# A change to a kernel

A Trainium2 kernel in raw Bass. Each change is traced through the code before it is run; then its result is given, and at the end why.

## The inputs

From the reference program:

~~~python
D_MODEL = 1024
BATCH = 1
SEQ = 512
DEPTH = 1
DEC_BATCH = 8
DEC_SEQ = 1
PAST_LEN = 4096
PAGE_SIZE = 128
W_SCONV = D_MODEL
K_SCONV = 3
W_CCONV = D_MODEL
K_CCONV = 31
D_IN_ALL = 3 * W_SCONV + 2 * W_CCONV + 2 * D_MODEL
N_EXPERTS = 64
TOP_K = 8
N_GROUPS = 8
TOPK_GROUPS = 4
D_EXPERT = D_MODEL // 4
D_SHARED = D_EXPERT
ROUTED_SCALE = 2.5
RMS_EPS = 1e-6
LN_EPS = 1e-5
kernel_name = "hybrid_gconv_conformer_moe_step"
_drawn_inputs = setup_inputs
def setup_inputs(seed: int = 0) -> dict:
    key = jax.random.key(seed)
    ks = list(jax.random.split(key, 40))
    nrm = lambda k, shape, s: jax.random.normal(k, shape, jnp.float32) * s
    L, D, E, F = DEPTH, D_MODEL, N_EXPERTS, D_EXPERT
    return {
        'x_prompt': nrm(ks[0], (BATCH, SEQ, D), 1.0),
        'x_sample': nrm(ks[1], (DEC_BATCH, DEC_SEQ, D), 1.0),
        'state_sconv': nrm(ks[2], (L, DEC_BATCH, K_SCONV - 1, W_SCONV), 1.0),
        'state_cconv': nrm(ks[3], (L, DEC_BATCH, K_CCONV - 1, W_CCONV), 0.5),
        'c_prompt': nrm(ks[4], (BATCH, D), 1.0),
        'c_sample': nrm(ks[5], (DEC_BATCH, D), 1.0),
        'w_ada': nrm(ks[6], (L, D, 6 * D), 0.5 * D ** -0.5),
        'b_ada': nrm(ks[7], (L, 6 * D), 0.02),
        'g_pre1': 1.0 + nrm(ks[8], (L, D), 0.02),
        'g_post1': 1.0 + nrm(ks[9], (L, D), 0.02),
        'g_pre2': 1.0 + nrm(ks[10], (L, D), 0.02),
        'g_post2': 1.0 + nrm(ks[11], (L, D), 0.02),
        'w_in': nrm(ks[12], (L, D, D_IN_ALL), D ** -0.5),
        'w_sconv': nrm(ks[13], (L, K_SCONV, W_SCONV), K_SCONV ** -0.5),
        'w_out_a': nrm(ks[14], (L, W_SCONV, D), W_SCONV ** -0.5),
        'w_cconv': nrm(ks[15], (L, K_CCONV, W_CCONV), K_CCONV ** -0.5),
        'b_cconv': nrm(ks[16], (L, W_CCONV), 0.02),
        'ln_g': 1.0 + nrm(ks[17], (L, W_CCONV), 0.02),
        'ln_b': nrm(ks[18], (L, W_CCONV), 0.02),
        'w_out_b': nrm(ks[19], (L, W_CCONV, D), W_CCONV ** -0.5),
        'b_out_b': nrm(ks[20], (L, D), 0.02),
        'w_o': nrm(ks[21], (L, D, D), D ** -0.5),
        'w_router': nrm(ks[22], (L, D, E), D ** -0.5),
        'e_bias': nrm(ks[23], (L, E), 0.01),
        'w1': nrm(ks[24], (L, E, D, F), D ** -0.5),
        'w3': nrm(ks[25], (L, E, D, F), D ** -0.5),
        'w2': nrm(ks[26], (L, E, F, D), F ** -0.5),
        'ws1': nrm(ks[27], (L, D, D_SHARED), D ** -0.5),
        'ws3': nrm(ks[28], (L, D, D_SHARED), D ** -0.5),
        'ws2': nrm(ks[29], (L, D_SHARED, D), D_SHARED ** -0.5),
    }
def setup_inputs(seed=0):
    import zlib
    import numpy as np
    out = dict(_drawn_inputs(seed))
    spreads = {}
    factors = {'g_post1': 3.122, 'g_post2': 8.0, 'ln_g': 5.758}
    for name, (base, spread) in spreads.items():
        noise = np.random.default_rng([zlib.crc32(name.encode()), seed]).standard_normal(out[name].shape)
        drawn = base * np.exp(spread * noise) if base else spread * noise
        out[name] = __import__('jax').numpy.asarray(drawn.astype(out[name].dtype))
    for name, factor in factors.items():
        out[name] = (out[name] * factor).astype(out[name].dtype)
    return out
~~~

## The kernel

This version passes the check below. Parts that the changes do not touch are left out, as marked.

~~~python
from contextlib import ExitStack
import concourse.bass as bass
from concourse import mybir
F32 = mybir.dt.float32
F32R = mybir.dt.float32r
F16 = mybir.dt.float16
I32 = mybir.dt.int32
U32 = mybir.dt.uint32
ALU = mybir.AluOpType
ACT = mybir.ActivationFunctionType
AX = mybir.AxisListType
ds = bass.ds
P = 128
RMS_EPS = 1e-6
LN_EPS = 1e-5
ROUTED_SCALE = 2.5
NEG = -1e30
def build_program(
    nc, x_prompt, x_sample, state_sconv, state_cconv, c_prompt, c_sample,
    w_ada, b_ada, g_pre1, g_post1, g_pre2, g_post2, w_in, w_sconv, w_out_a,
    w_cconv, b_cconv, ln_g, ln_b, w_out_b, b_out_b, w_o, w_router, e_bias,
    w1, w3, w2, ws1, ws3, ws2,
    y_prompt, y_sample, new_sconv_p, new_sconv_s, new_cconv_p, new_cconv_s,
):
    D = x_prompt.shape[2]
    NP = x_prompt.shape[1]
    NS = x_sample.shape[0]
    T = NP + NS
    HT = T // 2
    C = D // P
    KS, KC = w_sconv.shape[1], w_cconv.shape[1]
    E, FE = w1.shape[1], w1.shape[3]
    TT = (T + P - 1) // P
    LAST = T - (TT - 1) * P
    TOPK, NG, TOPG = 8, 8, 4
    EG = E // NG
    NSEQ = NS + 1
    STRIP = P // 2
    STRIPS = (T * TOPK + E * (STRIP - 1)) // STRIP
    STEPS = (STRIPS + 3) // 4 * 2
    JOBS = STEPS + 2
    FT = FE // P
    assert T % 2 == 0 and FT == 2 and C == 8 and LAST == NS and E == 64 and NP % P == 0
    h2_rows = nc.dram_tensor("h2_rows", (T, D), F32, kind="Internal").ap()
    y_rows = nc.dram_tensor("y_rows", (T * TOPK, D), F32, kind="Internal").ap()
    g2_rows = nc.dram_tensor("g2_rows", (NSEQ, D), F32, kind="Internal").ap()
    x1_dram = nc.dram_tensor("x1_dram", (T, D), F32, kind="Internal").ap()
    ctx = ExitStack()
    with ctx:
        def sb(name, shape, dt=F32):
            return ctx.enter_context(nc.sbuf_tensor(name, shape, dt))
        def sem(name):
            return ctx.enter_context(nc.semaphore(name))
        SLOT = 6144
        RING = 4
        R = C * T
        UNIT = C * P
        RAW0, SPLIT0, ROWS0 = 3 * R, 3 * R + 5 * UNIT, 3 * R + 9 * UNIT
        def parts(*sizes):
            with ExitStack() as inner:
                return [inner.enter_context(nc.sbuf_tensor(f"{n}", [P, size], dt)) for n, size, dt in sizes]
        DEEP = RING + 2
# ... lines 63 to 70 left out
        def tiles(t):
            return t[:, :].rearrange("p (c t) -> p c t", c=C)
# ... lines 73 to 80 left out
        NU = 7
# ... lines 82 to 85 left out
        def region(n):
            return act5[:, n * R:(n + 1) * R].rearrange("p (c t) -> p c t", c=C)
# ... lines 88 to 106 left out
        RE = TT * E
        def rt(n):
            return xflat[:, n * RE:(n + 1) * RE].rearrange("p (i e) -> p i e", i=TT)
# ... lines 110 to 123 left out
        def slot_part(s_, a, n):
            if s_ < RING:
                return ring[:, s_, a:a + n]
            a += (s_ - RING) * SLOT + 2 * R
            return act5[:, a:a + n]
        def blocks(t):
            return t.rearrange("p (b d) -> p b d", b=4)
        YF = 4 * D
# ... lines 132 to 138 left out
        ident = sb("ident", [P, P])
# ... lines 140 to 143 left out
        CG = 4
        fold = sb("fold", [P, NSEQ])
        eps = sb("eps", [P, 2])
        NV = 512
# ... lines 148 to 156 left out
        def cbuf(n):
            return conv[:, sum(wide_n[:n]):sum(wide_n[:n + 1])]
# ... lines 159 to 161 left out
        spread = conv[:, D:D + 4 * P]
# ... lines 163 to 170 left out
        NA, NB = TOPK * P // 2, TOPK * JOBS
# ... lines 172 to 192 left out
        def s8(n):
            return sm[:, n, :].rearrange("p (i k) -> p i k", k=8)
# ... lines 195 to 198 left out
        first_at, steps_of, used_by, half_of, few = (table[:, n, :] for n in range(5))
        gidx = sb("gidx", [P, 6], I32)
        sidx = sb("sidx", [P, 6], I32)
        red = sb("red", [P, 4])
# ... lines 203 to 210 left out
        ps = ctx.enter_context(nc.psum_tensor("ps", [P, 8, 512], F32))
        V_ADA, V_PRE1, V_POST1, V_PRE2, V_SC, V_BC, V_LG, V_LB, V_OB = 0, 48, 56, 64, 72, 96, 104, 112, 120
        V_WC, V_SA, V_POST2 = 128, 376, 504
        consts = sem("consts")
        crow_in, vrow_in, x_in, st_in, late_in = (sem(n) for n in ("crow_in", "vrow_in", "x_in", "st_in", "late_in"))
        out_done = sem("out_done")
        w_big = [sem(f"w_big_{s}") for s in range(DEEP)]
        w2_in = [sem(f"w2_in_{s}") for s in range(DEEP)]
        spill = sem("spill")
        w_late = sem("w_late")
        w_raw = [sem(f"w_raw_{s}") for s in range(NU)]
        items_used = sem("items_used")
        dve_step = sem("dve_step")
        pool_step = sem("pool_step")
        names = ("w_hi w_lo ada_row arow_done ada_T h_dve va_hi_act va_lo_pool h_lo_dve cv_lo_dve m_lo_dve sg_done ain_done acs_done abs_done glu_done ada2_done u_done v_done va_done "
                 "pa_chain pool_chain "
                 "vecs_pe vecs_act cT_pe cT_act xT_pe xT_act xs_pe xs_act xsq_act xstat_pe xrt_act stB_pe stB_act csilu_act "
                 "s1_dve xn_dve h_act h_s_dve tails_pe tailrows_act p2_dve "
                 "mean_pe cen_dve lrt_act ln_dve s_act x1_dve x1n_dve h2_act h2_s_dve logits_pe "
                 "lt_act score0_dve score_s_act mask_dve rank_pe idx_dve table_dve late_chain t_dve "
                 "g_done m_done m_chain t_cp stat_mm sqd idx_ab idx_mm hx_T hx_done "
                 "m_hi_dve gp_pe gm_dve early_dve early_pe x1t_T x1t_done x1t_dve h2_dve oneE_dve token_act turn_pool sh_mm sh_ev sh_act "
                 "exT xe_act xe_dve ex1 ex3 ex_sil ex_mul exA ea_act "
                 "ex_y ex_yd gcopy scopy passed yb_free es_dve es_pe "
                 "yacc fin_sq fin_rt fin_out").split()
        S = {n: sem(n) for n in names}
        rows_out = [sem(f"rows_out{b}") for b in range(2)]
        xg_in = sem("xg_in")
        y_out = [sem(f"y_out{b}") for b in range(2)]
        y_first_in = sem("y_first_in")
        y_last_in = [sem(f"y_last_in{b}") for b in range(TT - 1)]
        order = tuple(range(TT))
        tile_out = [sem(f"tile_out{b}") for b in range(3)]
        g2_out, g2_in = sem("g2_out"), sem("g2_in")
        bank_of = (6, 0, 2, 4, 6)
        smp_in = sem("smp_in")
        LA = 7
        def flat(ap):
            return ap.rearrange("p c t -> p (c t)")
        half = [(0, HT), (HT, T)]
        block = ctx.enter_context(nc.Block())
        @block.sync
        def _(sp):
            def w_src(t, col, n):
                return t[0, :, col:col + n].rearrange("(k p) n -> p k n", p=P)
# ... lines 256 to 259 left out
            def passed():
                sp.sem_inc(S["passed"], 1)
            with sp.Fori(0, C // 2) as it:
                def ada_chunk(s):
                    chunk = sp.snap(it * 1024 + (s * 512 + 2 * D), min_val=2 * D, max_val=6 * D - 512)
                    sp.wait_ge(S["ada_row"], it * 2 + (s + 4))
                    passed()
                    sp.dma_start(ada_w[2], w_ada[0, :, ds(chunk, 512)].rearrange("(k p) n -> p k n", p=P)
                                 ).then_inc(w_late, 16)
# ... lines 269 to 291 left out
            def up_weights(e, slot):
                for w_, m in ((w1, 0), (w3, 1)):
                    sp.dma_start(w13[slot][:, m],
                                 w_[0, ds(e, 1), :, :].rearrange("a (p k) n -> p (a k n)", p=P)).then_inc(w_big[slot], 16)
            def down_weights(e, slot):
                sp.dma_start(w2raw[slot],
                             w2[0, ds(e, 1), :, :].rearrange("a (k p) n -> p (a k) n", p=P)).then_inc(w2_in[slot], 16)
# ... lines 299 to 309 left out
            sp.wait_ge(rows_out[1], 16 * 2)
            sp.wait_ge(S["sh_mm"], 2 * FT)
            up_weights(5, 0)
            down_weights(5, 0)
            sp.wait_ge(S["table_dve"], 1)
            def refill(e, before, u):
                slot = (u + 1) % DEEP
                steps = sp.value_load(used_by[0:1, ds(before, 1)], min_val=1, max_val=STEPS)
                sp.wait_ge(S["ex3"], steps)
                passed()
                up_weights(e, slot)
                sp.wait_ge(S["ex_y"], steps + 1)
                passed()
                down_weights(e, slot)
# ... lines 324 to 327 left out
                refill(E // DEEP * DEEP + u, E // DEEP * DEEP + (u - DEEP), u)
            def slot_free(e):
                steps = sp.value_load(used_by[0:1, e:e + 1], min_val=1, max_val=STEPS)
                sp.wait_ge(S["ex_y"], steps + 1)
                passed()
            def x1_back(i):
                n = P if i < TT - 1 else LAST
                sp.dma_start(x1b[i][0:n, :], x1_dram[i * P:i * P + n, :]).then_inc(spill, 16)
            def tile_rows(dst, i, h, landed):
                at = i * P * TOPK + h * P * TOPK // 2
                sp.dma_start(dst[i], y_rows[at:at + P * TOPK // 2, :].rearrange("(b p) d -> p b d", p=P)).then_inc(landed, 16)
            sp.wait_ge(spill, 16 * TT)
            slot_free(E - 6)
            sp.dma_start(ws2_back, w_src(ws2, 0, D)).then_inc(w_late, 16)
            slot_free(E - 5)
            x1_back(0)
            x1_back(1)
            sp.wait_ge(S["late_chain"], LA * TT)
            sp.wait_ge(S["early_dve"], 2)
            def rows_there(n):
                passes_gone = sp.value_load(few[0:1, 4 + n:5 + n], min_val=4, max_val=STEPS + 3)
                sp.wait_ge(S["yb_free"], passes_gone)
                passed()
            rows_there(0)
            for i in range(3):
                tile_rows(y_first, i, 1, y_first_in)
            slot_free(E - 4)
            x1_back(2)
            x1_back(3)
            tile_rows(y_first, 3, 1, y_first_in)
            slot_free(E - 3)
            x1_back(TT - 1)
            sp.wait_ge(g2_out, 16)
            sp.dma_start(G2, g2_rows[0:1, :].to_broadcast([P, D])).then_inc(g2_in, 16)
            rows_there(1)
            tile_rows(y_last, 0, 0, y_last_in[0])
            slot_free(E - 2)
# ... lines 365 to 370 left out
            rows_there(4)
            sp.wait_ge(S["early_pe"], 1)
            tile_rows(y_last, 3, 0, y_last_in[3])
            rows_there(TT)
# ... lines 375 to 384 left out
        def _(pool):
            n_step = [0]
            def link(ins):
                n_step[0] += 1
                ins.then_inc(pool_step, 1)
                pool.wait_ge(pool_step, n_step[0])
# ... lines 391 to 396 left out
            pool.sem_inc(S["yb_free"], 3)
# ... lines 398 to 426 left out
            for dst, pattern, base in ((kv[:, 0:TT - 1, :], [[half_rows, TT - 1], [half_rows, 2], [1, 4]], -half_rows),
# ... lines 428 to 430 left out
                link(pool.tensor_copy(dst, ioti[:, 0:n].rearrange("p (i k) -> p i k", k=TOPK) if base < 0 else ioti[:, 0:n]))
            pool.tensor_scalar(valid[:, :], tokp1[:, :], T + 0.5, None, ALU.is_lt).then_inc(consts, 1)
            pool.wait_ge(S["vecs_act"], 1)
            def split_lo(n, raw_slot, b):
                pool.wait_ge(S["w_hi"], n + 1)
                pool.tensor_tensor(wsplit[:, b, 1], raw[raw_slot], wsplit[:, b, 0], ALU.subtract).then_inc(S["w_lo"], 1)
            def gated(j):
                pool.wait_ge(S["v_done"], j + 2)
                pool.wait_ge(S["abs_done"], j + 2)
                pool.tensor_tensor(va[:, ds(j, 1), :].rearrange("p a t -> p (a t)"), vv, abs_, ALU.mult).then_inc(S["va_done"], 1)
            def va_rest(c):
                pool.wait_ge(S["va_hi_act"], c + 1)
                pool.tensor_tensor(va_lo[:, c, :], va[:, c, :], va_hi[:, c, :], ALU.subtract).then_inc(S["va_lo_pool"], 1)
# ... lines 444 to 472 left out
            def shared_gated(f):
                pool.wait_ge(S["sh_ev"], 2 * f + 2)
                pool.tensor_tensor(scr[:, 2 + f, :], sg[:, :], rs[:, :], ALU.mult).then_inc(S["sh_act"], 1)
            def turn(i):
                pool.wait_ge(S["oneE_dve"], i + 1)
                pool.tensor_tensor(oneB[:, i, :, 1, :], oneEs[i % 2], kv[:, i, :].unsqueeze(2).to_broadcast([P, TOPK, JOBS]), ALU.mult
                                   ).then_inc(S["turn_pool"], 1)
            for i in range(3):
                turn(i)
# ... lines 482 to 490 left out
            def wait_here():
                pool.sem_inc(S["passed"], 1)
            def gather(p, u):
                pool.tensor_copy(gidx[:, u:u + 1], idxT[:, ds(p, 1)]).then_inc(S["gcopy"], 1)
                pool.wait_ge(S["gcopy"], p + 1)
                wait_here()
                pool.indirect_dma_start(out=xg, out_offset=None, in_=h2_rows,
                                        in_offset=bass.IndirectOffsetOnAxis(ap=gidx[:, u:u + 1], axis=0),
                                        bounds_check=last_row, oob_is_err=False).then_inc(xg_in, 16)
            def scatter(p, u):
                pool.wait_ge(S["ex_yd"], p + 3)
                pool.tensor_copy(sidx[:, u:u + 1], rowT[:, ds(p, 1)]).then_inc(S["scopy"], 1)
                pool.wait_ge(S["scopy"], p + 1)
                wait_here()
                pool.indirect_dma_start(out=y_rows, out_offset=bass.IndirectOffsetOnAxis(ap=sidx[:, u:u + 1], axis=0),
                                        in_=yb[:, u, :], in_offset=None,
                                        bounds_check=last_y, oob_is_err=False).then_inc(y_out[u], 16)
            def rows_gone(u, gone):
                pool.wait_ge(y_out[u], gone)
                pool.sem_inc(S["yb_free"], 1)
            def step(it, u, gone, first=False):
                p = it * 2 + u
                pool.wait_ge(S["exT"], p * 2 + 2)
                gather(p + 1, 1 - u)
                if not first or it > 0:
                    scatter(p - 2, u)
                if not first or p > 2:
                    rows_gone(1 - u, gone + 16 * u)
# ... lines 519 to 550 left out
            pool.sem_inc(S["yb_free"], 1)
        @block.scalar
        def _(act):
            def mark(ins, name):
                ins.then_inc(S[name], 1)
# ... lines 556 to 596 left out
            def split_hi(raw_slot, b, loads):
                act.wait_ge(w_raw[raw_slot], loads)
                act.activation(wsplit[:, b, 0], raw[raw_slot], ACT.Copy).then_inc(S["w_hi"], 1)
# ... lines 600 to 611 left out
            def va_split(c):
                act.wait_ge(S["va_done"], c + 2)
                act.activation(va_hi[:, c, :], va[:, c, :], ACT.Copy).then_inc(S["va_hi_act"], 1)
            def taken(dst, func, bank, done):
                for h, (a, b) in enumerate(half):
                    ins = act.activation(dst(a, b), ps[:, bank + h, 0:HT], func)
                ins.then_inc(S[done], 1)
            def ada_rows(row, before):
                act.wait_ge(S["ada_row"], row)
                act.wait_ge(S["ada_T"], before)
                act.activation(arow[:, 0:512], ps[:, 4, :], ACT.Copy).then_inc(S["arow_done"], 1)
# ... lines 623 to 657 left out
            def preload(func):
                act.activation(red[:, 3:4], eps[:, 0:1], func)
            def next_unit(n):
                k = n - 56 + 2
                act.wait_ge(items_used, n + 1)
                split_hi(k % 4, n % 2, 16 * (8 + k // 4 + 1))
            def square(c):
                if c >= 4:
                    act.wait_ge(S["stat_mm"], c - 3)
                act.activation(scr[:, c % 4, :], cv[:, c, :], ACT.Square).then_inc(S["sqd"], 1)
            def silu(j):
                act.wait_ge(S["ln_dve"], j + 1)
                for dst in (s_hi, cv):
                    ins = act.activation(dst[:, j, :], cv[:, j, :], ACT.Silu, bias=vecs[:, V_LB + j:V_LB + j + 1],
                                         scale=vecs[:, V_LG + j:V_LG + j + 1])
                mark(ins, "s_act")
# ... lines 674 to 731 left out
            def x1_rows(i):
                n, b = (P if i < TT - 1 else LAST), (0, 2, 6, 0, 2)[i]
                act.wait_ge(S["x1t_T"], i + 1)
                act.activation(x1tok[0:n, i, :], ps[0:n, b:b + 2, :].rearrange("p b n -> p (b n)"), ACT.Copy).then_inc(S["x1t_done"], 1)
                act.wait_ge(S["x1t_done"], i + 1)
                act.dma_start(x1_dram[i * P:i * P + n, :], x1tok[0:n, i, :]).then_inc(spill, 16)
            for i in range(3):
# ... lines 739 to 751 left out
            for i in range(3, TT):
                n = P if i < TT - 1 else LAST
                act.wait_ge(S["x1t_dve"], i - 2)
                act.dma_start(x1_dram[i * P:i * P + n, :], x1tok[0:n, i, :]).then_inc(spill, 16)
            def h2_rows_out(i):
                n = P if i < TT - 1 else LAST
                act.wait_ge(S["hx_T"], i + 1)
                if i >= 2:
                    act.wait_ge(rows_out[i % 2], 16 * (i // 2))
                act.activation(hx[0:n, i % 2, :], ps[0:n, 4:6, :].rearrange("p b n -> p (b n)"), ACT.Copy).then_inc(S["hx_done"], 1)
                act.wait_ge(S["hx_done"], i + 1)
                act.dma_start(h2_rows[i * P:i * P + n, :], hx[0:n, i % 2, :]).then_inc(rows_out[i % 2], 16)
            def shared_gate(f):
                act.wait_ge(S["sh_mm"], 2 * f + 1)
                if f == 1:
                    act.wait_ge(S["sh_act"], 1)
                for h, (a, b) in enumerate(half):
                    ins = act.activation(sg[:, a:b], ps[:, h, 0:HT], ACT.Silu)
                ins.then_inc(S["sh_ev"], 1)
            def shared_value(f):
                act.wait_ge(S["sh_mm"], 2 * f + 2)
                for h, (a, b) in enumerate(half):
                    ins = act.activation(rs[:, a:b], ps[:, 2 + h, 0:HT], ACT.Copy)
                ins.then_inc(S["sh_ev"], 1)
            h2_rows_out(0)
            h2_rows_out(1)
# ... lines 778 to 780 left out
            def token(i):
                act.wait_ge(S["oneE_dve"], i + 1)
                act.activation(oneB[:, i, :, 0, :], oneEs[i % 2], ACT.Copy, scale=tokp1[:, i:i + 1]).then_inc(S["token_act"], 1)
            token(0)
            shared_value(0)
# ... lines 786 to 791 left out
            def first_rows(done):
                act.wait_ge(S["exT"], done)
                act.activation(flat(xe[:, 0:4, :]), ps[:, 0, :], ACT.Copy).then_inc(S["xe_act"], 1)
            def evict(p, u):
                act.wait_ge(S["ex_y"], p + 1)
                act.wait_ge(S["yb_free"], p + 1)
                act.activation(yb[:, 1 - u, :], ps[:, 4:6, :].rearrange("p b n -> p (b n)"), ACT.Copy).then_inc(S["ex_yd"], 1)
            first_rows(1)
            act.wait_ge(S["sh_act"], 2)
            act.wait_ge(S["table_dve"], 1)
            pairs = act.value_load(few[0:1, 0:1], min_val=E // 4, max_val=STEPS // 2)
            odd = act.value_load(few[0:1, 3:4], min_val=0, max_val=1)
            def one_pass(p, u):
                evict(p, u)
                act.wait_ge(S["ex1"], p + 1)
                act.activation(esil, ps[:, 2, 0:256], ACT.Silu).then_inc(S["ex_sil"], 1)
                for f in range(FT):
                    act.wait_ge(S["exA"], p * 2 + (f + 1))
                    act.activation(eactT[:, f, :], ps[:, 6 + f, 0:P], ACT.Copy).then_inc(S["ea_act"], 1)
                first_rows(p * 2 + 3)
# ... lines 812 to 830 left out
        def _(dve):
            counts = {}
            def link(ins, name=None, wait=True):
                key = name or "dve_step"
                counts[key] = counts.get(key, 0) + 1
                ins.then_inc(S[name] if name else dve_step, 1)
                if wait:
                    dve.wait_ge(S[name] if name else dve_step, counts[key])
            tt, ts, stt = dve.tensor_tensor, dve.tensor_scalar, dve.scalar_tensor_tensor
            def bc(ap, n):
                return ap.unsqueeze(len(ap.shape)).to_broadcast(list(ap.shape) + [n])
            dve.wait_ge(consts, 12)
            link(dve.tensor_reduce(m4[:, :], ident[:, :].rearrange("p (m k) -> p k m", k=4), AX.X, ALU.add), wait=False)
            link(dve.tensor_reduce(bm[:, :], ident[:, :].rearrange("p (m k) -> p m k", k=4), AX.X, ALU.add))
            link(dve.tensor_reduce(bms[:, :], bm[:, 0:2 * NS].rearrange("p (h t) -> p t h", h=2), AX.X, ALU.add), wait=False)
# ... lines 846 to 869 left out
            KA = 42
# ... lines 871 to 874 left out
                    def chain(ins):
                        n[0] += 1
                        ins.then_inc(S["pa_chain"], 1)
                        if n[0] > 1:
                            dve.wait_ge(S["pa_chain"], j * KA + (n[0] - 1))
                    def at(ap3):
                        return ap3.rearrange("p a n -> p (a n)")
# ... lines 882 to 926 left out
            dve.wait_ge(S["ada2_done"], C // 2 + 1)
            tt(ada[:, 5], ada[:, 5], bc(vecs[:, V_POST2:V_POST2 + C], NSEQ), ALU.mult).then_inc(S["p2_dve"], 1)
            def merge_a(j):
                dve.wait_ge(items_used, 57 + j)
                for h, (a, b) in enumerate(half):
                    ins = tt(mT[:, j, a:b], mT[:, j, a:b], ps[:, 2 * (j % 2) + h, 0:HT], ALU.mult)
                ins.then_inc(S["m_done"], 1)
            def cv_rest(c):
                dve.wait_ge(S["s_act"], c + 1)
                tt(cv_lo[:, c, :], cv[:, c, :], s_hi[:, c, :], ALU.subtract).then_inc(S["cv_lo_dve"], 1)
# ... lines 937 to 956 left out
            with dve.Fori(0, 2) as it:
                for jj in range(4):
# ... lines 959 to 965 left out
                    dve.wait_ge(S["m_chain"], j * 2 + 6)
                    tt(hj, mj, gj, ALU.add).then_inc(S["m_hi_dve"], 1)
                    tt(mj, mj, gj, ALU.add).then_inc(S["m_done"], 1)
                    dve.wait_ge(S["m_done"], j + 10)
                    tt(m_lo[:, ds(j, 1), :].rearrange("p a t -> p (a t)"), mj, hj, ALU.subtract).then_inc(S["m_lo_dve"], 1)
            dve.wait_ge(S["tailrows_act"], 1)
            tt(fold2, ident[:, 0:E], ident[:, E:2 * E], ALU.add).then_inc(S["p2_dve"], 1)
            link(tt(ada[:, 2], ada[:, 2], bc(vecs[:, V_POST1:V_POST1 + C], NSEQ), ALU.mult))
            link(stt(out=s1[:, :, :], in0=ada[:, 4], scalar=1.0, in1=bc(vecs[:, V_PRE2:V_PRE2 + C], NSEQ),
# ... lines 975 to 994 left out
            for c in range(C - 2, C):
                ts(hT[:, c, 0:NP], hT[:, c, 0:NP], s1[:, c, 0:1], ada[:, 3, c, 0:1], ALU.mult, ALU.add).then_inc(S["h2_dve"], 1)
            for i in range(3, TT):
                n, b = (P if i < TT - 1 else LAST), (0, 2, 6, 0, 2)[i]
                dve.wait_ge(S["x1t_T"], i + 1)
                dve.tensor_copy(x1tok[0:n, i, :], ps[0:n, b:b + 2, :].rearrange("p b n -> p (b n)")).then_inc(S["x1t_dve"], 1)
            dve.wait_ge(S["x1t_T"], TT)
            link(dve.memset(score[:, TT - 1, :], 0.5), "score0_dve")
            strips, incl, base1, one64, below = (e64[:, n, :] for n in range(5))
# ... lines 1004 to 1035 left out
            def each(ap):
                return ap.unsqueeze(1).to_broadcast([P, TT, E])
# ... lines 1038 to 1054 left out
            for i in range(TT):
                if i >= 2:
                    dve.wait_ge(S["token_act"], i - 1)
                    dve.wait_ge(S["turn_pool"], i - 1)
                tt(oneEs[i % 2], iot[:, 0:JOBS].unsqueeze(1).to_broadcast([P, TOPK, JOBS]), bc(gi[:, i, :], JOBS), ALU.is_equal).then_inc(S["oneE_dve"], 1)
                tt(oneA[:, i], iot[:, :].unsqueeze(1).to_broadcast([P, TOPK, P]), bc(g8[:, i, :], P), ALU.is_equal).then_inc(S["idx_ab"], 1)
            link(ts(below, incl, 1.0 / STRIP, slotid[:, 0:1], ALU.mult, ALU.is_le))
            link(dve.tensor_reduce(last_of[:, 0:1], val8[:, :, 4], AX.X, ALU.max), wait=False)
# ... lines 1063 to 1068 left out
            link(ts(unused, ps[:, 7, 0:JOBS], 0.5, 1e6, ALU.is_lt, ALU.mult), wait=False)
            link(ts(half_of, incl[0:1, :], 1.0 / STRIP, None, ALU.mult), wait=False)
            link(ts(used_by, incl[0:1, :], 1.0 / STRIP, 1.0, ALU.mult, ALU.add), wait=False)
            link(ts(few, incl[0:1, E - 1:E].to_broadcast([1, E]), 1.0 / STRIP, 1.0, ALU.mult, ALU.add))
            link(ts(half_of, half_of, 1, None, ALU.logical_shift_right), wait=False)
            link(ts(used_by, used_by, 1, None, ALU.logical_shift_right), wait=False)
            link(ts(few, few, 1, None, ALU.logical_shift_right))
            link(ts(few[:, 0:2], few[:, 0:2], 1, None, ALU.logical_shift_right))
            link(ts(few[:, 3:4], few[:, 3:4], 1, None, ALU.bitwise_and), wait=False)
            link(ts(few[:, 1:2], few[:, 1:2], -2.0, None, ALU.add), wait=False)
            link(dve.tensor_copy(steps_of[:, 0:1], half_of[:, 0:1]), wait=False)
            link(tt(steps_of[:, 1:E - 1], half_of[:, 1:E - 1], half_of[:, 0:E - 2], ALU.subtract), wait=False)
            link(tt(steps_of[:, E - 1:E], few[:, 2:3], half_of[:, E - 2:E - 1], ALU.subtract), wait=False)
            link(stt(out=unused, in0=ps[:, 7, 0:JOBS], scalar=float(TOPK // 2), in1=unused, op0=ALU.mult, op1=ALU.add))
            link(stt(out=rowT[:, :], in0=ps[:, 7, JOBS:2 * JOBS], scalar=float(P * TOPK // 2 - TOPK // 2), in1=unused, op0=ALU.add, op1=ALU.add), wait=False)
            dve.wait_ge(S["es_pe"], 1)
            turn_of, beyond = strip_i[0:1, :], below[0:1, :]
            first = ps[0:1, 6, 3 * P:4 * P].rearrange("a (p two) -> a p two", two=2)[:, :, 0]
            link(ts(turn_of, first, 1.0, 43.0, ALU.add, ALU.mult))
            link(ts(turn_of, turn_of, 8, None, ALU.logical_shift_right))
            link(stt(out=beyond, in0=turn_of, scalar=-float(DEEP), in1=first, op0=ALU.mult, op1=ALU.add))
            link(ts(one64[0:1, :], beyond, RING - 1.5, 2.0 * R, ALU.is_gt, ALU.mult))
            link(ts(beyond, beyond, 1.0, float(SLOT), ALU.add, ALU.mult))
            link(tt(first_at, beyond, one64[0:1, :], ALU.add), "table_dve")
            link(dve.tensor_reduce(red[0:1 + TT, 2:3], ps[0:1 + TT, 6, 0:P], AX.X, ALU.max), "early_dve", wait=False)
            dve.wait_ge(S["es_pe"], 2)
            last_pass = few[:, 4:5 + TT]
            link(ts(last_pass, ps[0:1, 6, P:P + 1 + TT], 4.0 * P - 1.0, None, ALU.add))
            link(ts(last_pass, last_pass, 7, None, ALU.logical_shift_right), wait=False)
            link(dve.tensor_copy(spread.rearrange("p (c k) -> p c k", k=4), bc(ident[:, :], 4)), "early_dve")
            tile_no = dve.alloc_register("tile_no")
            dve.reg_mov(tile_no, 0)
            def token_tile(i, u):
                n = [(0, 3)[u]]
                eight = wsum[:, 1, :]
                def chain(ins, wait=True):
                    n[0] += 1
                    ins.then_inc(S["late_chain"], 1)
                    if wait:
                        dve.wait_ge(S["late_chain"], i * LA + n[0])
                def at(ap):
                    return ap[:, ds(i, 1), :].rearrange("p a n -> p (a n)")
                def of_all(ap):
                    return at(ap).unsqueeze(1).to_broadcast([P, TOPK, E])
                if u > 0:
                    dve.wait_ge(S["late_chain"], i * LA + n[0])
                if u == 0:
                    chain(tt(eq, of_all(place_of), bc(at(val8), E), ALU.is_equal))
                    chain(tt(eqm, eq, of_all(score), ALU.mult))
                    chain(dve.tensor_reduce(eight, eqm, AX.X, ALU.add), wait=False)
                else:
                    chain(dve.tensor_reduce(wsum[:, 0, 0:1], eight, AX.X, ALU.add))
                    chain(dve.reciprocal(wsum[:, 0, 1:2], wsum[:, 0, 0:1]))
                    chain(tt(eight, eight, wsum[:, 0, 1:2].to_broadcast([P, TOPK]), ALU.mult))
                    chain(ts(at(gates), eight, ROUTED_SCALE, None, ALU.mult), wait=False)
            def second_rows(done):
                dve.wait_ge(S["exT"], done)
                dve.tensor_copy(flat(xe[:, 4:8, :]), ps[:, 1, :]).then_inc(S["xe_dve"], 1)
            second_rows(2)
            pairs = dve.value_load(few[0:1, 0:1], min_val=E // 4, max_val=STEPS // 2)
            odd = dve.value_load(few[0:1, 3:4], min_val=0, max_val=1)
            def one_pass(p):
                dve.wait_ge(S["ex_sil"], p + 1)
                dve.wait_ge(S["ex3"], p + 1)
                for f in range(FT):
                    cols = slice(f * P, (f + 1) * P)
                    tt(eact[:, cols], esil[:, cols], ps[:, 3, cols], ALU.mult).then_inc(S["ex_mul"], 1)
                second_rows(p * 2 + 4)
            with dve.Fori(0, pairs) as it:
                for u in range(2):
                    p = it * 2 + u
                    with dve.If(it < TT):
                        tile = dve.snap(tile_no, min_val=0, max_val=TT - 1)
                        token_tile(tile, u)
                        if u:
                            dve.reg_add(tile_no, tile_no, 1)
                    one_pass(p)
            with dve.If(odd > 0):
                one_pass(pairs * 2)
                dve.sem_inc(S["passed"], 1)
            dve.wait_ge(S["gp_pe"], 1)
            link(tt(gpart, ps[:, 3, 0:P].rearrange("p (n k) -> p n k", k=4), m4[:, :].unsqueeze(1).to_broadcast([P, P // 4, 4]), ALU.mult))
            link(dve.tensor_reduce(gcol, gpart, AX.X, ALU.add))
            link(tt(gmat.rearrange("p b i h m -> p (b i h) m"), bc(gcol, P // 4), bm[:, :].unsqueeze(1).to_broadcast([P, P // 4, P // 4]), ALU.mult), "gm_dve", wait=False)
            link(tt(gpart_s, ps[0:NS * TOPK, 2, 0:4], m4[0:NS * TOPK, :], ALU.mult))
            link(dve.tensor_reduce(gcol_s, gpart_s, AX.X, ALU.add))
# ... lines 1155 to 1171 left out
        def _(pe):
            def mark(ins, name):
                ins.then_inc(S[name], 1)
# ... lines 1175 to 1191 left out
            def stat(bank, src, c):
                for h, (a, b) in enumerate(half):
                    ins = mm(ps[:, bank + h, 0:HT], avg[:, :], src[:, a:b], start=(c == 0), stop=(c == C - 1))
                return ins
# ... lines 1196 to 1199 left out
            def conditioning(w, bank):
                for k in range(C):
                    at = k % CG * (P // CG)
                    ins = mm(ps[at:at + P // CG, bank, :], scT[:, k, :], w[:, k, :], start=(k < CG), stop=(k >= C - CG))
                ins.then_inc(S["ada_row"], 1)
# ... lines 1205 to 1231 left out
            def product(bank, w, src):
                for h, (a, b) in enumerate(half):
                    for k in range(C):
                        ins = mm(ps[:, bank + h, 0:HT], w[:, k, :], src[:, k, a:b], start=(k == 0), stop=(k == C - 1))
                return ins
            def split_product(n, b, bank, hi, lo):
                pe.wait_ge(S["w_lo"], n + NU + 1)
                for h, (p, q) in enumerate(half):
                    for k in range(C):
                        mm(ps[:, bank + h, 0:HT], wsplit[:, b, 0, k, :], hi[:, k, p:q], start=(k == 0), stop=False)
                        mm(ps[:, bank + h, 0:HT], wsplit[:, b, 0, k, :], lo[:, k, p:q], start=False, stop=False)
                        ins = mm(ps[:, bank + h, 0:HT], wsplit[:, b, 1, k, :], hi[:, k, p:q], start=False, stop=(k == C - 1))
                ins.then_inc(items_used, 1)
            def first_product(n, b, bank, hi, lo, hi_done, lo_done, apart=0):
                pe.wait_ge(S["w_lo"], n + NU + 1)
                def high(k):
                    pe.wait_ge(S[hi_done], k + 1)
                    for a in range(2):
                        for h, (p, q) in enumerate(half):
                            mm(ps[:, bank + h, 0:HT], wsplit[:, b, a, k, :], hi[:, k, p:q], start=(k == 0 and a == 0), stop=False)
                def low(k):
                    pe.wait_ge(S[lo_done], k + 1)
                    for h, (p, q) in enumerate(half):
                        ins = mm(ps[:, bank + h, 0:HT], wsplit[:, b, 0, k, :], lo[:, k, p:q], start=False, stop=(k == C - 1))
                    return ins
# ... lines 1257 to 1263 left out
            def ada_chunk(loads, rows):
                pe.wait_ge(w_late, loads)
                pe.wait_ge(S["arow_done"], rows)
                conditioning(ada_w[2], 4)
            def ada_turn(s, rows):
                pe.wait_ge(S["arow_done"], rows)
                for n in range(4):
                    at = (4 * s + n) * NSEQ
                    ins = mm(ps[:, 5, at:at + NSEQ], arow[:, n * P:(n + 1) * P], fold[:, :], start=True, stop=True)
                ins.then_inc(S["ada_T"], 1)
# ... lines 1274 to 1346 left out
            for i in range(TT):
                n = P if i < TT - 1 else LAST
                b = (0, 2, 6, 0, 2)[i]
                if i >= 3:
                    pe.wait_ge(S["x1t_done"], i - 2)
                elif i == 2:
                    pe.wait_ge(S["lrt_act"], 4)
                for c in range(C):
                    ins = tr(ps[0:n, b + c // 4, (c % 4) * P:(c % 4 + 1) * P], xT[:, c, i * P:i * P + n], ident[:, :])
                ins.then_inc(S["x1t_T"], 1)
            pe.wait_ge(S["h2_s_dve"], 1)
            pe.wait_ge(late_in, 32)
            for k in range(C):
                if k < C - 2:
                    pe.wait_ge(S["h2_act"], k + 1)
                else:
                    pe.wait_ge(S["h2_dve"], k - (C - 3))
                for h, (a, b) in enumerate(half):
                    at = k % 2 * E
                    ins = mm(ps[at:at + E, 4 + h, 0:HT], wr[:, k, :], hT[:, k, a:b], start=(k < 2), stop=(k >= C - 2))
            mark(ins, "logits_pe")
            pe.wait_ge(S["lt_act"], 2)
            pe.wait_ge(S["x1t_done"], 3)
            pe.wait_ge(S["p2_dve"], 2)
            for i in range(TT):
# ... lines 1372 to 1374 left out
            def h2_T(i):
                n = P if i < TT - 1 else LAST
                if i > 0:
                    pe.wait_ge(S["hx_done"], i)
                for c in range(C):
                    ins = tr(ps[0:n, 4 + c // 4, (c % 4) * P:(c % 4 + 1) * P], hT[:, c, i * P:i * P + n], ident[:, :])
                ins.then_inc(S["hx_T"], 1)
            def shared_up(f, m, h):
                w = ws13[:, m].rearrange("p (k n) -> p k n", k=C)[:, :, f * P:(f + 1) * P]
                a, b = half[h]
                for k in range(C):
                    ins = mm(ps[:, 2 * m + h, 0:HT], w[:, k, :], hT[:, k, a:b], start=(k == 0), stop=(k == C - 1))
                if h == 1:
                    ins.then_inc(S["sh_mm"], 1)
            h2_T(0)
            pe.wait_ge(w_late, 16 * C + 32)
            pe.wait_ge(S["x1t_done"], 3)
            pe.wait_ge(S["x1t_dve"], TT - 3)
            shared_up(0, 0, 0)
            h2_T(1)
# ... lines 1395 to 1407 left out
            h2_T(4)
            pe.wait_ge(S["sh_ev"], 1)
            shared_up(1, 0, 0)
            shared_up(1, 0, 1)
            for i in range(TT):
                pe.wait_ge(S["idx_ab"], i + 1)
                pe.wait_ge(S["token_act"], i + 1)
                pe.wait_ge(S["turn_pool"], i + 1)
                for k in range(TOPK):
                    ins = mm(ps[:, 7, 0:2 * JOBS], oneA[:, i, k, :], oneB[:, i, k, :, :].rearrange("p a n -> p (a n)"), start=(i == 0 and k == 0),
# ... lines 1418 to 1420 left out
            mm(ps[0:1 + TT, 6, 0:P], last_of, ident[:, :], start=True, stop=True)
            mm(ps[0:1, 6, 3 * P:4 * P], red[:, 0:1], ident[:, :], start=True, stop=True).then_inc(S["es_pe"], 1)
            pe.wait_ge(S["sh_ev"], 2)
            shared_up(1, 1, 0)
            shared_up(1, 1, 1)
            pe.wait_ge(S["sh_ev"], 3)
            def rows_T(h):
                v = xg.rearrange("s (m c) -> s c m", c=C)
                for c in range(4 * h, 4 * h + 4):
                    ins = tr(ps[:, h, (c % 4) * P:(c % 4 + 1) * P], v[:, c, :], ident[:, :])
                return ins
            def up_product(bank, w):
                for k in range(C):
                    for a in range(2):
                        ins = mm(ps[a * STRIP:(a + 1) * STRIP, bank, 0:FE], xe[:, k, a * STRIP:(a + 1) * STRIP], w[a][:, k, :],
                                 start=(k == 0), stop=(k == C - 1))
                return ins
            def act_T(f):
                return tr(ps[:, 6 + f, 0:P], eact[:, f * P:(f + 1) * P], ident[:, :])
            def down_products(w, k):
                for h in range(2):
                    for a in range(2):
                        ins = mm(ps[a * STRIP:(a + 1) * STRIP, 4 + h, :], eactT[:, k, a * STRIP:(a + 1) * STRIP],
                                 w[a][:, k, h * 512:(h + 1) * 512], start=(k == 0), stop=(k == FT - 1))
                return ins
            pe.wait_ge(xg_in, 16)
            rows_T(0).then_inc(S["exT"], 1)
            rows_T(1).then_inc(S["exT"], 1)
            pe.wait_ge(S["sh_ev"], 4)
            pe.wait_ge(S["early_dve"], 1)
            mm(ps[0:1, 6, P:P + 1 + TT], red[0:1 + TT, 2:3], ident[0:1 + TT, 0:1 + TT], start=True, stop=True).then_inc(S["es_pe"], 1)
            pe.wait_ge(S["early_dve"], 2)
            at_step = pe.alloc_register("step_pe")
            pe.reg_mov(at_step, 0)
            entries = table[:, :, :].rearrange("a n e -> a (n e)")
            next_at = pe.alloc_register("next_at_pe")
            next_steps = [pe.alloc_register(f"next_steps_pe{n}") for n in range(3)]
            pe.reg_load(next_at, first_at[0:1, 0:1])
            for n in range(3):
                pe.reg_load(next_steps[n], steps_of[0:1, n:n + 1])
            def expert(e, u, turn):
                slot = (u + 1) % DEEP
                steps = pe.snap(next_steps[u % 3], min_val=0, max_val=STEPS)
                pe.wait_ge(w_big[slot], turn * 32 + (48 if slot < RING else 32))
                pe.wait_ge(w2_in[slot], turn * 16 + 16)
                with pe.If(steps > 0):
                    with pe.Fori(0, steps) as n:
                        p = pe.snap(at_step, min_val=0, max_val=STEPS - 1)
                        at_slot = pe.snap(next_at, min_val=0, max_val=slot_at[DEEP - 1])
# ... lines 1470 to 1494 left out
            for u in range(E % DEEP):
                expert(E // DEEP * DEEP + u, u, E // DEEP)
            passes = pe.value_load(few[0:1, 2:3], min_val=E // 2, max_val=STEPS)
            def shared_down(n):
                i, f = order[n], bank_of[n]
                rows = P if i < TT - 1 else LAST
                for h in range(2):
                    for k in range(FT):
                        mm(ps[0:rows, f + h, :], scr[:, 2 + k, i * P:i * P + rows], ws2_back[:, k, h * 512:(h + 1) * 512],
                           start=(k == 0), stop=False)
            def gated_rows(n, h, src):
                i, f = order[n], bank_of[n]
                for c in range(2):
                    for b in range(4):
                        ins = mm(ps[32 * b:32 * b + 32, f + c, :], gmat[:, b, i, h, :], src[i][:, b, c * 512:(c + 1) * 512],
                                 start=False, stop=(h == 0))
                return ins
            def last_sums(n):
                pe.wait_ge(y_last_in[order[n]], 16)
                mark(gated_rows(n, 0, y_last), "stat_mm")
            pe.wait_ge(S["late_chain"], LA * TT)
            for b in range(4):
                mm(ps[:, 3, 32 * b:32 * b + 32], spread[:, b * P:(b + 1) * P],
                   gates[:, 0:TT - 1, :].rearrange("p i k -> p (i k)"), start=True, stop=True)
            for h in range(2):
                ins = mm(ps[32 * h:32 * h + 32, 2, 0:4], spread[0:NS, 0:4 * NS],
                         gates[0:NS, TT - 1, 4 * h:4 * h + 4], start=True, stop=True)
            mark(ins, "gp_pe")
            pe.wait_ge(w_late, 16 * C + 48)
            shared_down(0)
            pe.wait_ge(S["gm_dve"], 2)
            pe.wait_ge(y_first_in, 16 * (TT - 1))
            mark(gated_rows(0, 1, y_first), "early_pe")
            pe.wait_ge(S["xe_act"], passes + 1)
            pe.wait_ge(S["xe_dve"], passes + 1)
            shared_down(1)
            last_sums(0)
            gated_rows(1, 1, y_first)
            pe.wait_ge(S["ex_yd"], passes + 2)
            for n in range(2, TT - 1):
# ... lines 1535 to 1544 left out
_INS = ['x_prompt', 'x_sample', 'state_sconv', 'state_cconv', 'c_prompt', 'c_sample', 'w_ada', 'b_ada',
        'g_pre1', 'g_post1', 'g_pre2', 'g_post2', 'w_in', 'w_sconv', 'w_out_a', 'w_cconv', 'b_cconv', 'ln_g', 'ln_b',
        'w_out_b', 'b_out_b', 'w_o', 'w_router', 'e_bias', 'w1', 'w3', 'w2', 'ws1', 'ws3', 'ws2']
def kernel(**inputs):
# ... lines 1549 to 1554 left out
    for name in _INS:
        a = _np.ascontiguousarray(inputs[name])
        arrays[f"in_{name}_dram"] = a
        args.append(nc.dram_tensor(f"in_{name}_dram", a.shape, _mybir.dt.from_np(a.dtype), kind="ExternalInput").ap())
    x_p, x_s, st_a, st_b = (inputs[n].shape for n in ("x_prompt", "x_sample", "state_sconv", "state_cconv"))
    shapes = [x_p, x_s, (st_a[0], x_p[0], st_a[2], st_a[3]), st_a, (st_b[0], x_p[0], st_b[2], st_b[3]), st_b]
    for i, shape in enumerate(shapes):
        args.append(nc.dram_tensor(f"out_{i}_dram", shape, _mybir.dt.float32, kind="ExternalOutput").ap())
# ... lines 1563 to 1566 left out
~~~

## The check

Each version is built for the chip and then run in the instruction-level simulator with its race detector on. The run must end, and the outputs must be finite and agree with the reference within bounds. A version can fail by a data race, a semaphore race, a deadlock, NaN or inf, wrong values, a read of memory that it has not written, or a refusal by the build. The simulator fills memory that was never written with NaN and refuses most reads of bytes that still belong to an earlier tile.

## Change 1, to the kernel above

~~~diff
--- before.py
+++ after.py
@@ -229,7 +229,7 @@
                  "mean_pe cen_dve lrt_act ln_dve s_act x1_dve x1n_dve h2_act h2_s_dve logits_pe "
                  "lt_act score0_dve score_s_act mask_dve rank_pe idx_dve table_dve late_chain t_dve "
                  "g_done m_done m_chain t_cp stat_mm sqd idx_ab idx_mm hx_T hx_done "
-                 "m_hi_dve gp_pe gm_dve early_dve early_pe x1t_T x1t_done x1t_dve h2_dve oneE_dve token_act turn_pool sh_mm sh_ev sh_act "
+                 "m_hi_dve gp_pe gm_dve early_dve early_pe last_pass_dve x1t_T x1t_done x1t_dve h2_dve oneE_dve token_act turn_pool sh_mm sh_ev sh_act "
                  "exT xe_act xe_dve ex1 ex3 ex_sil ex_mul exA ea_act "
                  "ex_y ex_yd gcopy scopy passed yb_free es_dve es_pe "
                  "yacc fin_sq fin_rt fin_out").split()
@@ -343,7 +343,7 @@
             x1_back(0)
             x1_back(1)
             sp.wait_ge(S["late_chain"], LA * TT)
-            sp.wait_ge(S["early_dve"], 2)
+            sp.wait_ge(S["last_pass_dve"], 1)
             def rows_there(n):
                 passes_gone = sp.value_load(few[0:1, 4 + n:5 + n], min_val=4, max_val=STEPS + 3)
                 sp.wait_ge(S["yb_free"], passes_gone)
@@ -1091,11 +1091,6 @@
             link(ts(beyond, beyond, 1.0, float(SLOT), ALU.add, ALU.mult))
             link(tt(first_at, beyond, one64[0:1, :], ALU.add), "table_dve")
             link(dve.tensor_reduce(red[0:1 + TT, 2:3], ps[0:1 + TT, 6, 0:P], AX.X, ALU.max), "early_dve", wait=False)
-            dve.wait_ge(S["es_pe"], 2)
-            last_pass = few[:, 4:5 + TT]
-            link(ts(last_pass, ps[0:1, 6, P:P + 1 + TT], 4.0 * P - 1.0, None, ALU.add))
-            link(ts(last_pass, last_pass, 7, None, ALU.logical_shift_right), wait=False)
-            link(dve.tensor_copy(spread.rearrange("p (c k) -> p c k", k=4), bc(ident[:, :], 4)), "early_dve")
             tile_no = dve.alloc_register("tile_no")
             dve.reg_mov(tile_no, 0)
             def token_tile(i, u):
@@ -1125,6 +1120,11 @@
                 dve.wait_ge(S["exT"], done)
                 dve.tensor_copy(flat(xe[:, 4:8, :]), ps[:, 1, :]).then_inc(S["xe_dve"], 1)
             second_rows(2)
+            dve.wait_ge(S["es_pe"], 2)
+            last_pass = few[:, 4:5 + TT]
+            link(ts(last_pass, ps[0:1, 6, P:P + 1 + TT], 4.0 * P - 1.0, None, ALU.add), "early_dve")
+            link(ts(last_pass, last_pass, 7, None, ALU.logical_shift_right), "last_pass_dve", wait=False)
+            link(dve.tensor_copy(spread.rearrange("p (c k) -> p c k", k=4), bc(ident[:, :], 4)), "last_pass_dve", wait=False)
             pairs = dve.value_load(few[0:1, 0:1], min_val=E // 4, max_val=STEPS // 2)
             odd = dve.value_load(few[0:1, 3:4], min_val=0, max_val=1)
             def one_pass(p):
@@ -1513,6 +1513,7 @@
                 pe.wait_ge(y_last_in[order[n]], 16)
                 mark(gated_rows(n, 0, y_last), "stat_mm")
             pe.wait_ge(S["late_chain"], LA * TT)
+            pe.wait_ge(S["last_pass_dve"], 2)
             for b in range(4):
                 mm(ps[:, 3, 32 * b:32 * b + 32], spread[:, b * P:(b + 1) * P],
                    gates[:, 0:TT - 1, :].rearrange("p i k -> p (i k)"), start=True, stop=True)
~~~

### Trace

1. The diff, hunk by hunk.
   - Names: one new semaphore, `last_pass_dve`.
   - SP: the wait before `rows_there` changes from `early_dve` 2 to `last_pass_dve` 1. It guards the loads of `few[0:1, 4 + n:5 + n]`.
   - DVE: the `es_pe` 2 wait, both `last_pass` operations and the `spread` copy leave their old place.
   - DVE: the block returns after `second_rows(2)`. The add now raises `early_dve`, and the shift and copy raise `last_pass_dve` without a wait. They touch bank 6, `few[:, 4:5+TT]` and `conv[:, D:D+4P]`.
   - PE: a wait for `last_pass_dve` 2 is added before the products that read `spread`.

2. Does the new semaphore fit? The printed `names` string holds about 110, and the separate ones add roughly 50, including 6 + 6 + 7 weight semaphores. That is near 160. The Trainium skill's overview gives 256 per core. No memory is added.

3. What does `early_dve` count now? The reduce into `red[0:1 + TT, 2:3]` makes it 1. PE waits for 1, then issues the product that reads `red` and raises `es_pe` to 2. The add makes it 2 and, through `link`'s default, DVE waits for `counts["early_dve"]` = 2. PE still has `pe.wait_ge(S["early_dve"], 2)` before its experts. Both values remain reachable.

4. Could PE overwrite bank 6 while DVE reads it? The only bank 6 read in the moved block is `ps[0:1, 6, P:P + 1 + TT]` in the add. Its own completion raises `early_dve` to 2. The first `act_T(0)` into bank 6 comes after PE's wait for 2. The shift and copy now outside that wait touch SBUF only, so the bank is safe.

5. Does the new order make a cycle? DVE now waits for `exT` 2 before `es_pe` 2. PE issues `rows_T(0)` and `rows_T(1)`, each raising `exT`, before `sh_ev` 4, `early_dve` 1 and the `es_pe` product. Neither transpose waits on the moved block: the lines ahead of them are `xg_in` 16 and `sh_ev` 3. `early_dve` 1 is raised by the reduce ahead of `second_rows(2)`. The sequence reduce, exT 2, es_pe 2, early_dve 2 closes without a cycle.

6. `second_rows(2)` is now freed from `es_pe` 2; is its access too early? It reads bank 1, written by `rows_T(1)`, whose last transpose raises `exT` to 2. Concurrent ACT work is `shared_value(1)` on banks 2 and 3 or `first_rows(1)` on bank 0; PE's next product is in bank 6. No bank is shared.
   Could `xe` overlay storage that the lost wait protected? Its declaration is left out. The lost ordering covers `sh_ev` 4, which is ACT writing `rs`. Pool reads `rs` afterwards in `shared_gated(1)`, which `es_pe` 2 never ordered, so that wait was not what kept `xe` apart from `rs`. PE's earlier reads precede `exT` 2 in matmul completion order. Nothing printed conflicts.

7. Are the `few` entries finished when read? The add is waited for through `early_dve` 2, so the shift reads landed data. The skill's vector page warns that the DRAIN does not protect a same-engine read after write; this wait does. The shift itself raises `last_pass_dve` to 1, and SP loads after waiting for 1.
   Could the copy's increment meet SP's wait instead? Both are on DVE, which the TensorE page calls strict FIFO, with the shift first. Each increment rides its own instruction, so 1 means the shift and 2 the copy.

8. Who needs the dropped wait after the copy? DVE next loads `few[0:1, 0:1]` and `few[0:1, 3:4]`, outside `4:5+TT`. Entry 3's mask was issued without a wait, but later `dve_step` waits cover it. Printed DVE lines do not read `spread`. PE reads it in the `gp_pe` products after the new wait for 2, and the `spread[0:NS, ...]` product follows in the same queue.
   The copy's overwrite of `conv` still follows `es_pe` 2.

9. Do counters elsewhere shift? Two `dve_step` increments vanish, but `link` builds waits from `counts`, so values follow. `late_chain` is unchanged. `xe_dve` still reaches 1 from `second_rows(2)`. The add's operands are unchanged and the shift keeps its integer form.
   Partly left out: `expert`, and some Pool and ACT tails; an unseen waiter on `early_dve` for `spread` cannot be excluded.

10. No printed line yields a fault. The riskiest new access is PE's read of `spread` after an unwaited DVE copy, closed by `pe.wait_ge(S["last_pass_dve"], 2)`. Next is SP's load of `few`, closed by the wait for 1. The forecast is that the version passes.

Verdict before the run: it passes the check (chance of passing: 90 in 100).

### Result

The version passed the check. It also gave the right result on a Trainium2 chip.

## Why change 1 passed

A near version failed with a data race:

~~~text
PsumBankConflict: PSUM bank conflict (core 0): Activation READ(ps) and the earlier DVE READ(ps) both use PSUM bank 5, partitions 0-31, and nothing orders them: the earlier instruction is DVE instruction #628 and engine Activation is only synchronized with DVE instructions through #625.
Prior Instruction I-3513 : DVE TensorScalarPtr wait:S[es_pe]>=2 out=[dt.int32@table_set+260:[[320, 1], [1, 6]]] in=[dt.float32@ps_set+2560:[[4096, 1], [1, 6]], 511] op0=AluOpType.add reverse0=False op1=AluOpType.bypass reverse1=False apply_transpose=False is_tensor_scalar_addr=False is_scalar_tensor_tensor=False is_tensor_tensor_scan=False negate_second_output=False  update:S[early_dve]++1
[cut]
~~~

From that version to this one:

~~~diff
--- before.py
+++ after.py
@@ -1123,5 +1123,5 @@
             dve.wait_ge(S["es_pe"], 2)
             last_pass = few[:, 4:5 + TT]
-            link(ts(last_pass, ps[0:1, 5, 0:1 + TT], 4.0 * P - 1.0, None, ALU.add), "early_dve")
+            link(ts(last_pass, ps[0:1, 6, P:P + 1 + TT], 4.0 * P - 1.0, None, ALU.add), "early_dve")
             link(ts(last_pass, last_pass, 7, None, ALU.logical_shift_right), "last_pass_dve", wait=False)
             link(dve.tensor_copy(spread.rearrange("p (c k) -> p c k", k=4), bc(ident[:, :], 4)), "last_pass_dve", wait=False)
@@ -1449,5 +1449,5 @@
             pe.wait_ge(S["sh_ev"], 4)
             pe.wait_ge(S["early_dve"], 1)
-            mm(ps[0:1, 5, 0:1 + TT], red[0:1 + TT, 2:3], ident[0:1 + TT, 0:1 + TT], start=True, stop=True).then_inc(S["es_pe"], 1)
+            mm(ps[0:1, 6, P:P + 1 + TT], red[0:1 + TT, 2:3], ident[0:1 + TT, 0:1 + TT], start=True, stop=True).then_inc(S["es_pe"], 1)
             pe.wait_ge(S["early_dve"], 2)
             at_step = pe.alloc_register("step_pe")
~~~

The moved add reads `ps[0:1, 6, P:P + 1 + TT]`, so every later user of bank 6 must come behind it. Its completion raises `early_dve` to 2, and PE passes `pe.wait_ge(S["early_dve"], 2)` before the expert code that uses `act_T`, whose output is `ps[:, 6 + f, 0:P]`. ACT copies that bank only after `act.wait_ge(S["exA"], p * 2 + (f + 1))`. The transposed `eact` is also written by DVE's `one_pass`, which is issued after `link` has waited for the add. The exA increment itself is in left-out lines.

The near version put the same value in bank 5. Its message names DVE #628, I-3513, reading `ps` for `early_dve`, and an Activation read ordered with DVE only through #625. That Activation read is likely the first `evict`, which copies `ps[:, 4:6, :]` behind `ex_y` and `yb_free`. Pool pre-raises `yb_free` by 3, and the `+ 1` in `steps + 1` suggests one `ex_y` increment before the first pass, so neither wait need follow the add.

The deciding rule is that two engines may not use one bank and quadrant at once, reads against reads included. It comes from the Trainium skill's PSUM page and the message. The readers of the moved results are held by `last_pass_dve` 1 (SP) and 2 (PE).

The trace in hindsight. Step 4 came closest: it tied the bank 6 read to `early_dve` 2. It asked only about a PE overwrite, though; ACT's reads, which are what the near version's message is about, were not tested. The missing closure is `exA` together with DVE's own order. Steps 5 and 7 soundly close the cycle and SP's load. Step 6's list of concurrent ACT work is incomplete: after `first_rows(1)` ACT goes on to `evict` on banks 4 and 5, though its conclusion for bank 1 stands. No other false step was found. The semaphore counts hold: 109 names and 47 separate ones, 156 in all. Steps 4, 6 and 9 lean on left-out code (`expert`, the storage of `xe`, unseen waiters on `early_dve`). The result shows no fault in this run from those doubts, on the simulator or the chip.

To carry over. When a PSUM read is moved later on its engine, check every other engine that touches the same bank, readers included, for a wait chain through that read's completion, and not just the engine that next writes the bank.
